# A change to a kernel

A Trainium2 kernel in raw Bass. Each change is traced through the code before it is run; then its result is given, and at the end why.

## The inputs

From the reference program:

~~~python
D_MODEL = 1024
BATCH = 1
SEQ = 256
DEPTH = 1
D_MIX = D_MODEL
D_LRU = D_MIX // 2
N_LRU_BLOCKS = 8
LRU_BLOCK = D_LRU // N_LRU_BLOCKS
CONV_WIDTH = 4
RG_C = 8.0
N_HEADS = 8
HEAD_DIM = (D_MIX - D_LRU) // N_HEADS
D_ATTN = N_HEADS * HEAD_DIM
ROT_DIM = HEAD_DIM // 4
ROPE_THETA = 500000.0
MOBA_BLOCK = 256
MOBA_TOPK = 3
Q_CHUNK = 8
MEM_LEN = 256
N_XHEADS = 4
XHEAD_DIM = D_MODEL // N_XHEADS
N_GROUPS = 4
EXPERTS_PER_GROUP = 8
N_EXPERTS = N_GROUPS * EXPERTS_PER_GROUP
EXPERT_TOPK = 2
D_FF_EXPERT = D_MODEL // 2
MOE_ROWS = 128
D_IN = 2 * D_LRU + 3 * D_ATTN
EPS = 1e-6
kernel_name = 'hymba_rglru_moba_hmoe_block'
~~~

The reference program's inputs, by name, type and shape:

~~~text
x: float32 [1, 256, 1024]
mem: float32 [1, 256, 1024]
norm_mix: float32 [1, 1024]
w_in: float32 [1, 1024, 2560]
conv_w: float32 [1, 4, 512]
conv_b: float32 [1, 512]
w_rg: float32 [1, 8, 64, 64]
b_rg: float32 [1, 512]
w_ig: float32 [1, 8, 64, 64]
b_ig: float32 [1, 512]
lru_lambda: float32 [1, 512]
norm_lru_out: float32 [1, 512]
norm_attn_out: float32 [1, 512]
w_out: float32 [1, 1024, 1024]
norm_cross: float32 [1, 1024]
norm_mem: float32 [1, 1024]
w_xq: float32 [1, 1024, 1024]
w_xkv: float32 [1, 1024, 2048]
w_xo: float32 [1, 1024, 1024]
norm_ffn: float32 [1, 1024]
w_router_group: float32 [1, 1024, 4]
b_router_group: float32 [1, 4]
w_router_expert: float32 [1, 1024, 32]
b_router_expert: float32 [1, 32]
w_gate_up: float32 [1, 32, 1024, 1024]
w_down: float32 [1, 32, 512, 1024]
norm_final: float32 [1024]
~~~

## The kernel

This version passes the check below. Parts that the changes do not touch are left out, as marked.

~~~python
from contextlib import ExitStack
import concourse.bass as bass
import numpy as np
from concourse import mybir
F32 = mybir.dt.float32
F32R = mybir.dt.float32r
I32 = mybir.dt.int32
ALU = mybir.AluOpType
ACT = mybir.ActivationFunctionType
AX = mybir.AxisListType
P = 128
D = 1024
S = 256
NH = S // P
KC = D // P
DL = 512
CT = DL // P
# ... lines 18 to 24 left out
EXPERTS = 32
PER_GROUP = EXPERTS // GROUPS
FF = 512
EPS = 1e-6
UNIT = 4096
# ... lines 30 to 35 left out
GELU_CUBE = 0.044715
EXPERT_UNITS = [(11, 7, 8), (10, 6, 9), (1, 2, 0), (3, 4, 5)]
STREAM = ["x_lru", "q", "k", "v", "g_lru", "xk0", "xk1", "out_lru", "out_attn", "xv0",
          "xq0", "xq1", "xv1", "xo0", "xo1"]
BY_COLUMNS = {"x_lru", "g_lru", "xk0", "xk1", "xq0", "xq1"}
HALVES = 2 * len(STREAM)
HALF = UNIT // 2
# ... lines 43 to 50 left out
PARAMS = {}
# ... lines 52 to 55 left out
N_PARAMS = sum(n for _, n in PARAMS.values())
N_ROUTES = GROUPS + EXPERTS
CONSTS = {}
for _name, _cols in (("ident", P), ("before", P), ("causal", S), ("ones", P), ("iota", EXPERTS),
                     ("cos", NH * HALF_ROT), ("sin", NH * HALF_ROT), ("power", 4)):
# ... lines 61 to 66 stand in the diff
        a, n = CONSTS[name]
        t[:, a:a + n] = value
    i = np.arange(P)
# ... lines 70 to 79 left out
    put("power", -0.5)
    return t
def lay_out_params(inputs):
# ... lines 83 to 88 stand in the diff
    blocks = np.zeros((P, 2, CT, P), np.float32)
    for n, name in enumerate(("w_rg", "w_ig")):
        w = np.asarray(inputs[name])[0]
# ... lines 92 to 94 left out
    return np.concatenate([router.reshape(KC, P, N_ROUTES).transpose(1, 0, 2).reshape(P, -1),
                           np.broadcast_to(bias, (P, N_ROUTES)), blocks.reshape(P, -1)], axis=1)
# ... lines 97 to 109 stand in the diff
JOBS += [(f"out{c}", 1) for c in (4, 5)] + [("ss", 1)] + [(f"out{c}", 1) for c in (2, 3, 6, 7)]
JOBS += [(f"Th{c}", 2) for c in (0, 1)] + [(f"xv{c}", 1) for c in (0, 1)] + [(f"Th{c}", 2) for c in (2, 3)]
JOBS += [(f"xq{c}", 1) for c in range(4)] + [("xv2", 1)]
# ... lines 113 to 124 left out
for _n, (_name, _parts) in enumerate(JOBS):
    _b = LATE.get(_name, _n % BANKS)
    BANK_OF[_name], FREED_BEFORE[_name] = _b, _reads[_b]
    _fills[_b] += 1
# ... lines 129 to 135 stand in the diff
        def sem(name):
            return ctx.enter_context(nc.semaphore(name))
        with (nc.sbuf_tensor("landing", [P, 2 * UNIT], F32) as landing,
              nc.sbuf_tensor("split_w", [P, 3 * UNIT], F32R) as split_w,
              nc.sbuf_tensor("split_act", [P, 2 * UNIT], F32R) as split_act,
# ... lines 141 to 143 left out
        ctab = sb("ctab", [P, N_CONSTS + N_PARAMS])
# ... lines 145 to 156 left out
        stat = sb("stat", [P, 64])
        soft = sb("soft", [P, 64])
        lru = sb("lru", [P, 32])
        flag = sb("flag", [P, 1], I32)
        psum = ctx.enter_context(nc.psum_tensor("psum", [P, BANKS, 512], F32))[:]
        def unit(u):
            return ring[:, u * UNIT:(u + 1) * UNIT]
# ... lines 164 to 170 left out
        def param(name, c=None):
            a, n = PARAMS[name]
            return ctab[:, a:a + n] if c is None else ctab[:, a + c:a + c + 1]
        def bank(b):
            return psum[:, b, :]
        def pb(job):
            return bank(BANK_OF[job])
# ... lines 178 to 183 left out
        gate_r = tiles(scratch(7, 1024, 1024))
        gate_i = tiles(scratch(7, 2048, 1024))
        gx = tiles(scratch(7, 3072, 1024))
        xraw = tiles(scratch(7, 0, 2048), KC)
        sqT = tiles(scratch(7, 1024, 2048), KC)
        PAD = S + CONV - 1
        xlp = tiles(scratch(8, 0, CT * PAD))
# ... lines 191 to 194 left out
        xkT = tiles(scratch(9, 0, 2048), KC)
        qkT = tiles(scratch(9, 2048, 2048), 2 * CT)
        mraw = tiles(scratch(10, 0, 2048), KC)
        memtok = tiles(scratch(10, 2048, 2048), NH)
        bcx, bcm = scratch(8, 3088, S), scratch(8, 3088 + S, S)
# ... lines 200 to 202 left out
        xv = tiles(scratch(10, 0, 2048), NH)
# ... lines 204 to 223 left out
        ms_ = pair(split_act, UNIT, KC)
        def raw(m, c):
            return landing[:, HALF * (m % RAW):HALF * (m % RAW) + HALF].rearrange("p (c t) -> p c t", c=c)
        def chunks_of(m):
            return KC if STREAM[m // 2] in BY_COLUMNS else CT
        def rt(n, m=EXPERTS):
            return small[:, 256 + 64 * n:256 + 64 * n + NH * m].rearrange("p (h e) -> p h e", h=NH)
        logit = small[:, 0:72].rearrange("p (h e) -> p h e", h=NH)
# ... lines 232 to 255 stand in the diff
        raw_loaded = [sem(f"raw_loaded{r}") for r in range(RAW)]
        w_hi, w_lo, w_lo_pool = sem("w_hi"), sem("w_lo"), sem("w_lo_pool")
        xT_loaded = [sem(f"xT_loaded{n}") for n in range(3)]
        w_first_loaded = [sem(f"w_first_loaded{n}") for n in range(2)]
# ... lines 260 to 266 stand in the diff
        router_loaded, bd_loaded = sem("router_loaded"), sem("bd_loaded")
        zeroed = sem("zeroed")
        dve_step, act_step, pool_step = sem("dve_step"), sem("act_step"), sem("pool_step")
        sumsq, meansq, rstd = sem("sumsq"), sem("meansq"), sem("rstd")
        sub_rstd = sem("sub_rstd")
        conv_done = sem("conv_done")
        lambda_abs, lambda_exp, lru_params = sem("lambda_abs"), sem("lambda_exp"), sem("lru_params")
# ... lines 274 to 293 left out
        ov_loaded, ov_gu, ov_tanh, ov_half, ov_hid = (
            sem("ov_loaded"), sem("ov_gu"), sem("ov_tanh"), sem("ov_half"), sem("ov_hid"))
# ... lines 296 to 302 left out
        ov_gu_w = [unit(u).rearrange("p (c n) -> p c n", c=CT) for u in (0, 1)]
        ov_down_w = unit(2).rearrange("p (c n) -> p c n", c=CT)
# ... lines 305 to 309 left out
        SS, MS, RS = 0, 16, 32
        SUB, FINAL = 8, 12
# ... lines 312 to 315 left out
        def await_fill(eng, job):
            eng.wait_ge(filled[BANK_OF[job]], FILLS[job])
        def await_read(eng, job):
            eng.wait_ge(freed[BANK_OF[job]], FREED_AFTER[job])
# ... lines 320 to 326 left out
        def await_half_used(eng, m):
            if LAST_JOB[m]:
                await_fill(eng, LAST_JOB[m])
            else:
                eng.wait_ge(half_used, sum(j is None for j in LAST_JOB[:m + 1]))
        block = ctx.enter_context(nc.Block())
        @block.sync
# ... lines 334 to 365 stand in the diff
                    load_expert(0, 0, 0)
                if m == MIXER_DONE_AT:
                    await_fill(sp, "out7")
# ... lines 369 to 371 left out
            await_split(sp, HALVES - 4)
            load_expert(2, 2, 0, (0,))
            await_fill(sp, "xs3")
            load_expert(1, 1, 0, (1,))
            for c in range(4):
                await_fill(sp, f"Txp{c}")
            load_expert(1, 1, 2, (1,))
            await_fill(sp, "xv3")
            load_expert(1, 1, 1)
            await_split(sp, HALVES - 3)
            load_expert(2, 2, 0, (1,))
            await_fill(sp, "xpv3")
            load_expert(1, 1, 0, (0,))
            load_expert(1, 1, 2, (0,))
            for side in range(2):
                await_split(sp, HALVES - 2 + side)
                load_expert(2, 2, 2, (side,))
            await_half_used(sp, HALVES - 3)
            load_expert(2, 2, 1)
            await_half_used(sp, HALVES - 2)
            load_expert(3, 3, 0)
            await_half_used(sp, HALVES - 1)
            load_expert(3, 3, 1)
            load_expert(3, 3, 2)
            with sp.Fori(1, BATCHES) as g:
                for j in range(BATCH):
                    for part in range(2):
                        for side in range(2):
                            sp.wait_ge(gu_used, 4 * BATCH * g + (4 * (j - BATCH) + 2 * part + side + 1))
                            load_expert(BATCH * g + j, j, part, (side,))
                    sp.wait_ge(y_done, BATCH * g + (j + 1 - BATCH))
                    load_expert(BATCH * g + j, j, 2)
            sp.wait_ge(gu_used, 4 * (EXPERTS - BATCH + 1))
            sp.dma_start(gain_final, norm_final.partition_broadcast(P)).then_inc(gain_loaded, 16)
            await_read(sp, "over")
            over = sp.value_load(flag[0:1, 0:1])
            with sp.If(over > 0):
                sp.wait_ge(scattered, NH * BATCHES)
# ... lines 410 to 418 stand in the diff
                    sp.dma_start(out_d[:, h, 512 * cb:512 * cb + 512], fin[:, h, 512 * cb:512 * cb + 512]
                                 ).then_inc(stored, 16)
            sp.wait_ge(stored, 2 * 16 * NH)
        @block.tensor
        def _(pe):
# ... lines 424 to 428 left out
            def end(ins, job):
                ins.then_inc(filled[BANK_OF[job]], 1)
# ... lines 431 to 468 left out
            def broadcast(job):
                b = begin(job)
                for h in range(NH):
                    i = mm(b[:, P * h:P * h + P], ones, diag[:, h], start=True, stop=True)
                end(i, job)
# ... lines 474 to 487 left out
            pe.wait_ge(early_loaded, 16)
            pe.wait_ge(diag_ready, 1)
# ... lines 490 to 495 stand in the diff
                for c in range(2):
# ... lines 497 to 506 left out
            for c in range(4):
                await_read(pe, f"Tqk{c}")
# ... lines 509 to 520 left out
            for n in range(HEADS):
                job, k = f"s1{2 * (n // 4) + n % 2}", n // 2 % 2
# ... lines 523 to 530 stand in the diff
            pe.wait_ge(snorm, 2)
# ... lines 532 to 545 left out
            for c in range(6):
                await_read(pe, f"Tp{c}")
            for h in range(NH):
                await_read(pe, f"v{h}")
# ... lines 550 to 719 left out
            await_read(pe, "over")
            over = pe.value_load(flag[0:1, 0:1])
            with pe.If(over > 0):
# ... lines 723 to 728 left out
                i.then_inc(ov_turned, 1)
# ... lines 730 to 736 stand in the diff
                            for k in range(KC):
                                i = mm(bank(GATHER + c), ov_x[:, k, P * h:P * h + P],
                                       ov_gu_w[k // CT][:, k % CT, 512 * c:512 * c + 512], start=k == 0, stop=k == KC - 1)
# ... lines 740 to 756 left out
        def _(act):
            steps = [0]
            def link(ins):
                steps[0] += 1
                ins.then_inc(act_step, 1)
                act.wait_ge(act_step, steps[0])
            def copy(dst, src, scale=1.0, bias=0.0):
                return nc.scalar.activation(dst, src, ACT.Identity, scale=scale, bias=bias)
            def release(ins, job):
                ins.then_inc(freed[BANK_OF[job]], 1)
            def split_hi(m):
# ... lines 768 to 770 left out
                copy(slot(m, chunks_of(m))[0], raw(m, chunks_of(m))).then_inc(w_hi, 1)
            def sum_squares(src, stage, halves=range(NH)):
                for h in halves:
                    col = SS + 2 * (stage - 1) + h
                    nc.scalar.activation(sq, src[:, h], ACT.Square, accum_out=stat[:, col:col + 1]
                                         ).then_inc(sumsq, 1)
                    act.wait_ge(sumsq, 2 * (stage - 1) + h + 1)
            def scaled(job, dst, col):
                await_fill(act, job)
                release(copy(dst, pb(job), stat[:, RS + col:RS + col + 1]), job)
            def turned_hi(prefix, dst, gain, cs=range(4)):
                for c in cs:
                    await_fill(act, f"{prefix}{c}")
                    for k in range(2):
                        i = copy(dst[0][:, 2 * c + k], pb(f"{prefix}{c}")[:, 256 * k:256 * k + 256],
                                 param(gain, 2 * c + k))
                    release(i, f"{prefix}{c}")
            def plain(job, dst, c=2):
# ... lines 789 to 794 stand in the diff
                if n == 0:
                    act.wait_ge(params_loaded, 16)
# ... lines 797 to 800 left out
                copy(hi[:, a:b], raw(0, KC)[:, a:b]).then_inc(w_hi_first if n < 2 else w_hi, 1)
# ... lines 802 to 807 left out
            act.wait_ge(lambda_abs, 1)
# ... lines 809 to 818 stand in the diff
            split_hi(5)
            split_hi(6)
            act.wait_ge(rstd, 1)
            for h in range(NH):
                scaled(f"q{h}", qk[:, h, 0:512], h)
            split_hi(7)
# ... lines 825 to 830 stand in the diff
                    await_fill(act, f"{gate}{c}")
                    for k in range(2):
                        t = 2 * c + k
                        release(nc.scalar.activation(dst[:, t], pb(f"{gate}{c}")[:, 256 * k:256 * k + 256], ACT.Tanh,
                                                     scale=0.5, bias=lru[:, 4 * n + t:4 * n + t + 1]), f"{gate}{c}")
            for c in range(2):
                await_read(act, f"rg{c}")
# ... lines 838 to 841 left out
            for t in range(CT):
                i = nc.scalar.activation(gate_r[:, t], gate_r[:, t], ACT.Tanh, scale=lru[:, 8 + t:9 + t],
                                         bias=lru[:, 8 + t:9 + t])
            i.then_inc(t2_ready, 1)
# ... lines 846 to 851 stand in the diff
                scaled(f"v{h}", v[:, h], h)
            for c in (0, 2):
# ... lines 854 to 861 stand in the diff
                    i = nc.scalar.activation(p[:, n], p[:, n], ACT.Exp, bias=soft[:, 8 * h + n:8 * h + n + 1],
                                             accum_out=soft[:, 16 + 8 * h + n:17 + 8 * h + n])
                i.then_inc(sexp, 1)
                if h == 0:
# ... lines 866 to 877 stand in the diff
            split_hi(15)
            split_hi(16)
            for c in range(2):
                await_fill(act, f"pv{c}")
# ... lines 882 to 891 left out
            split_hi(21)
# ... lines 893 to 899 stand in the diff
            split_hi(25)
            plain("xq2", xqT[:, 4:6])
            split_hi(26)
            act.wait_ge(xscale, 1)
            for h in range(NH):
                for c in range(2):
                    job = f"xs{2 * h + c}"
                    act.wait_ge(xmax, 2 * h + c + 1)
                    for k in range(2):
                        n = 2 * c + k
                        i = nc.scalar.activation(xp[:, h, n], pb(job)[:, 256 * k:256 * k + 256], ACT.Exp,
# ... lines 911 to 917 stand in the diff
            for c in range(4):
                plain(f"xpv{c}", ys_[0][:, 2 * c:2 * c + 2])
            split_hi(28)
            split_hi(29)
            def turned_tokens(c):
                await_fill(act, f"Tf{c}")
# ... lines 924 to 928 left out
            for h in range(NH):
                await_read(act, f"xo{2 + h}")
# ... lines 931 to 937 left out
            with act.Fori(0, BATCHES) as g:
                for j in range(BATCH):
# ... lines 940 to 947 left out
                    copy(hidT, bank(HY)[:, 256:256 + P]).then_inc(hidT_ready, 1)
# ... lines 949 to 953 left out
            await_read(act, "over")
            over = act.value_load(flag[0:1, 0:1])
            with act.If(over > 0):
                with act.Fori(0, EXPERTS) as e:
                    for h in range(NH):
                        n = NH * e + (h + 1)
                        act.wait_ge(ov_gu, n)
                        nc.scalar.activation(ov_th, bank(4), ACT.Tanh, scale=0.5).then_inc(ov_tanh, 1)
                        act.wait_ge(ov_hidT_done, n)
                        copy(ov_ht, bank(HY)).then_inc(ov_hidT, 1)
                act.wait_ge(ov_added, NH * EXPERTS + 1)
            for h in range(NH):
                act.wait_ge(scattered, NH * (BATCHES - 1) + h + 1)
                nc.scalar.activation(final_squares.rearrange("p (c n) -> p c n", c=2), psum[:, 2 * h:2 * h + 2, :], ACT.Square,
                                     accum_out=stat[:, SS + FINAL + h:SS + FINAL + h + 1]).then_inc(final_sq, 1)
                act.wait_ge(final_sq, h + 1)
# ... lines 970 to 976 stand in the diff
            def split_lo(m):
# ... lines 978 to 996 stand in the diff
                if part:
                    for c in range(2):
                        await_first_read(pool, f"pv{c}")
# ... lines 1000 to 1007 stand in the diff
            for stage in (3, 4):
                pool.wait_ge(meansq, stage)
                power(2 * (stage - 1), 2, rstd)
# ... lines 1011 to 1017 left out
        def _(dve):
            steps = [0]
            V = nc.vector
            def link(ins):
                steps[0] += 1
                ins.then_inc(dve_step, 1)
                dve.wait_ge(dve_step, steps[0])
            def release(ins, job):
                ins.then_inc(freed[BANK_OF[job]], 1)
# ... lines 1027 to 1029 left out
            def split_lo(m):
                dve.wait_ge(w_hi, m + 1)
                hi, lo = slot(m, chunks_of(m))
                V.tensor_tensor(lo, raw(m, chunks_of(m)), hi.bitcast(F32), ALU.subtract).then_inc(w_lo, 1)
            def mean_squares(stage):
                dve.wait_ge(sumsq, 2 * stage)
                mean(2 * (stage - 1), 2, D).then_inc(meansq, 1)
            def diagonals(stage):
                dve.wait_ge(rstd, stage)
                for h in range(NH):
                    col = RS + 2 * (stage - 1) + h
                    i = V.tensor_scalar(diag[:, h], ident, stat[:, col:col + 1], None, ALU.mult)
                i.then_inc(diag_ready, 1)
            def columns_scaled(job, dst, row):
# ... lines 1044 to 1052 stand in the diff
                for c in cs:
                    await_first_read(dve, f"{prefix}{c}")
# ... lines 1055 to 1058 left out
            def plain(job, dst, c=2):
                await_fill(dve, job)
                src = pb(job).rearrange("p (c t) -> p c t", c=c) if c else pb(job)
                release(V.tensor_copy(dst, src), job)
            hi, lo = slot(0, KC)
            dve.wait_ge(params_loaded, 16)
            for n, (a, b) in enumerate(FIRST_CHUNKS):
# ... lines 1066 to 1071 left out
                else:
                    dve.wait_ge(w_hi, 1)
# ... lines 1074 to 1085 stand in the diff
            columns_scaled("xl1", xlp[:, 2:4, CONV - 1:], bcx)
            split_lo(4)
            await_read(dve, "xl0")
            await_read(dve, "xl1")
            dve.wait_ge(zeroed, 1)
            conv_w, _ = PARAMS["conv_w"]
            def convolve(w):
                for t in range(CT):
                    tap = ctab[:, conv_w + CT * w + t:conv_w + CT * w + t + 1]
                    src = xlp[:, t, w:w + S]
# ... lines 1096 to 1101 left out
                else:
                    i.then_inc(conv_done, 1)
# ... lines 1104 to 1135 stand in the diff
            for h in range(NH):
                heads = qk[:, h].rearrange("p (n d) -> p n d", n=2 * HEADS)
# ... lines 1138 to 1148 left out
            for c in range(2):
                await_read(dve, f"ig{c}")
# ... lines 1151 to 1154 left out
            link(V.scalar_tensor_tensor(root, decay, 1.0, root, ALU.add, ALU.mult))
# ... lines 1156 to 1161 stand in the diff
            for t in range(CT):
                i = V.tensor_tensor_scan(xc[:, t], decay[:, t], root[:, t], 0.0, ALU.mult, ALU.add)
            i.then_inc(scanned, 1)
            for job, par in (("s0e", 0), ("s0o", 1)):
                await_fill(dve, job)
# ... lines 1167 to 1169 left out
            for job in ("s0e", "s0o"):
                await_read(dve, job)
            V.tensor_reduce(soft[:, 0:8], p0, AX.X, ALU.max, negate=True).then_inc(smax, 1)
            for c in range(4):
                await_fill(dve, f"s1{c}")
# ... lines 1175 to 1179 left out
            for c in range(4):
                await_read(dve, f"s1{c}")
            V.tensor_reduce(soft[:, 8:16], p1, AX.X, ALU.max, negate=True).then_inc(smax, 1)
            split_lo(13)
            def normalize(h, p):
                dve.wait_ge(sexp, h + 1)
                link(V.reciprocal(soft[:, 16 + 8 * h:24 + 8 * h], soft[:, 16 + 8 * h:24 + 8 * h]))
                V.tensor_tensor(p, p, soft[:, 16 + 8 * h:24 + 8 * h].unsqueeze(2).to_broadcast([P, HEADS, P * (h + 1)]),
# ... lines 1188 to 1197 stand in the diff
            V.scalar_tensor_tensor(ylru, gate_i, 0.5, xc, ALU.mult, ALU.mult).then_inc(ylru_ready, 1)
            dve.wait_ge(ylru_ready, 1)
            dve.wait_ge(ylru_hi, 1)
# ... lines 1201 to 1208 stand in the diff
            split_lo(15)
# ... lines 1210 to 1217 left out
            await_fill(dve, "ss")
# ... lines 1219 to 1221 left out
            def add_out(cb, part):
                for h in range(NH):
                    job = f"out{4 * cb + 2 * part + h}"
                    await_fill(dve, job)
                    if part:
                        await_read(dve, f"out{4 * cb + h}")
                    o = res[:, h, 512 * cb:512 * cb + 512]
                    col = RS + SUB + 2 * part + h
# ... lines 1230 to 1240 left out
            mean_squares(3)
# ... lines 1242 to 1248 stand in the diff
            split_lo(25)
            plain("xq3", xqT[:, 6:8])
            split_lo(26)
            dve.wait_ge(xscale, 1)
            for h in range(NH):
                for c in range(2):
                    job, col = f"xs{2 * h + c}", 32 + 4 * h + 2 * c
                    await_fill(dve, job)
# ... lines 1257 to 1261 left out
            for h in range(NH):
                for c in range(2):
                    await_read(dve, f"xs{2 * h + c}")
                r = soft[:, 40 + 4 * h:44 + 4 * h]
                link(V.reciprocal(r, r))
                V.tensor_tensor(xp[:, h], xp[:, h], r.unsqueeze(2).to_broadcast([P, XH, S]), ALU.mult).then_inc(xnorm, 1)
# ... lines 1268 to 1274 stand in the diff
                                        ys_[0][:, 2 * c:2 * c + 2].bitcast(F32), ALU.subtract), f"xpv{c}")
            split_lo(28)
            split_lo(29)
            def add_xo(cb):
                for h in range(NH):
                    job = f"xo{2 * cb + h}"
                    await_fill(dve, job)
                    o = res[:, h, 512 * cb:512 * cb + 512]
                    release(V.tensor_tensor(o, pb(job), o, ALU.add), job)
            def turned_tokens(c):
                await_fill(dve, f"Tf{c}")
# ... lines 1286 to 1295 left out
            dve.wait_ge(rstd, 4)
# ... lines 1297 to 1332 left out
            cand, pick1, pick2, picked, rest = (by_group(rt(n)) for n in range(1, 6))
# ... lines 1334 to 1401 left out
            with dve.If(many > 0):
# ... lines 1403 to 1415 left out
                with dve.Fori(0, EXPERTS) as e:
                    for h in range(NH):
                        n = NH * e + (h + 1)
                        dve.wait_ge(ov_tanh, n)
                        V.scalar_tensor_tensor(ov_th, ov_th, 1.0, bank(4), ALU.add, ALU.mult).then_inc(ov_half, 1)
# ... lines 1421 to 1427 left out
                dve.wait_ge(ov_added, NH * EXPERTS + 1)
            dve.wait_ge(gain_loaded, 16)
            for h in range(NH):
                dve.wait_ge(final_sq, h + 1)
                mean(FINAL + h, 1, D).then_inc(final_ms, 1)
                dve.wait_ge(final_rstd, h + 1)
                for cb in range(2):
                    n = slice(512 * cb, 512 * cb + 512)
# ... lines 1436 to 1449 stand in the diff
    args.append(nc.dram_tensor("out_0", (1, S, D), F32, kind="ExternalOutput").ap())
    block_kernel(nc, *args)
    r = run_bass_kernel_spmd(nc, [arrays], core_ids=[0])
    return r.results[0]["out_0"]
~~~

## The check

Each version is built for the chip and then run in the instruction-level simulator with its race detector on. The run must end, and the outputs must be finite and agree with the reference within bounds. A version can fail by a data race, a semaphore race, a deadlock, NaN or inf, wrong values, a read of memory that it has not written, or a refusal by the build. The simulator fills memory that was never written with NaN and refuses most reads of bytes that still belong to an earlier tile. The race detector takes semaphore waits and drains, with what follows from them, as order. Queue order serves between TensorE's matmuls and transposes, except in the row-tile case below; on another engine it does not order a compute instruction's write after an earlier compute instruction's read, whatever the distance. It also counts as data races, when nothing orders them, two engines on one PSUM bank and 32-partition quadrant, reads included; two matmuls from different row tiles of one tiling mode into one bank and quadrant; and two Pool instructions in which different Q7 cores both read or both write the same 16 partitions, the cores being counted from each operand's start partition. A wait on an engine's compute instruction covers its earlier compute instructions. Most reads of SBUF or PSUM bytes last written under another tensor's name are refused, padding included.

## Change 1, to the kernel above

~~~diff
--- before.py
+++ after.py
@@ -61,6 +61,7 @@
     CONSTS[_name] = (sum(n for _, n in CONSTS.values()), _cols)
 N_CONSTS = sum(n for _, n in CONSTS.values())
 FIRST_CHUNKS = ((0, 2), (2, 4), (4, KC))
+N_FIRST = N_PARAMS + P
 def constants():
     t = np.zeros((P, N_CONSTS), np.float32)
     def put(name, value):
@@ -83,6 +84,29 @@
     return np.concatenate([np.asarray(inputs[name]).reshape(n, P) for name, (_, n) in PARAMS.items()]).T
 def lay_out_turned(a):
     return np.asarray(a)[0].T.reshape(KC, P, S).transpose(1, 0, 2)
+def lay_out_dense(inputs):
+    def columns(name, a):
+        return np.asarray(inputs[name])[0].reshape(KC, P, -1).transpose(1, 0, 2)[:, :, a:a + 512]
+    source = {"x_lru": ("w_in", 0), "g_lru": ("w_in", 512), "q": ("w_in", 1024), "k": ("w_in", 1536), "v": ("w_in", 2048),
+              "xk0": ("w_xkv", 0), "xk1": ("w_xkv", 512), "xv0": ("w_xkv", 1024), "xv1": ("w_xkv", 1536),
+              "xq0": ("w_xq", 0), "xq1": ("w_xq", 512), "xo0": ("w_xo", 0), "xo1": ("w_xo", 512)}
+    t = np.zeros((HALVES, P, HALF), np.float32)
+    for m in range(HALVES):
+        name, part = STREAM[m // 2], m % 2
+        if name in ("out_lru", "out_attn"):
+            row = CT * (name == "out_attn")
+            block = columns("w_out", 512 * part)[:, row:row + CT, :]
+        elif name in BY_COLUMNS:
+            block = columns(*source[name])[:, :, 256 * part:256 * part + 256]
+        else:
+            block = columns(*source[name])[:, CT * part:CT * part + CT, :]
+        t[m] = block.reshape(P, HALF)
+    return t
+def lay_out_experts(inputs):
+    gate_up = np.asarray(inputs["w_gate_up"])[0].reshape(EXPERTS, 2, 2, 2, P, 2 * FF).transpose(0, 1, 2, 4, 3, 5)
+    down = np.asarray(inputs["w_down"])[0].reshape(EXPERTS, 2, 2, P, D).transpose(0, 1, 3, 2, 4)
+    return {"in_w_gate_up": np.ascontiguousarray(gate_up).reshape(EXPERTS, 2, 2, P, HALF),
+            "in_w_down": np.ascontiguousarray(down).reshape(EXPERTS, 2, P, HALF)}
 def lay_out_late(inputs):
     router = np.concatenate([np.asarray(inputs["w_router_group"])[0], np.asarray(inputs["w_router_expert"])[0]], axis=1)
     bias = np.concatenate([np.asarray(inputs["b_router_group"]), np.asarray(inputs["b_router_expert"])], axis=1)
@@ -97,13 +121,12 @@
 JOBS = []
 JOBS += [(f"xl{c}", 1) for c in range(2)]
 JOBS += [("bcx", 1)]
-JOBS += [(f"q{h}", 1) for h in range(2)] + [(f"k{h}", 1) for h in range(2)]
+JOBS += [(f"q{h}", 1) for h in range(2)] + [(f"k{h}", 1) for h in range(2)] + [("bcm", 1)]
 JOBS += [(f"rg{c}", 2) for c in range(2)] + [(f"ig{c}", 2) for c in range(2)]
 JOBS += [(f"v{h}", 1) for h in range(2)]
 JOBS += [(f"Tqk{c}", 1) for c in range(4)]
 JOBS += [(f"gl{c}", 1) for c in range(2)]
 JOBS += [("s0e", 1), ("s0o", 1)] + [(f"s1{c}", 1) for c in range(4)]
-JOBS += [("bcm", 1)]
 JOBS += [(f"xk{c}", 1) for c in range(4)]
 JOBS += [(f"Tp{c}", 1) for c in range(6)]
 JOBS += [(f"out{c}", 1) for c in (0, 1)] + [(f"pv{c}", 2) for c in range(2)]
@@ -129,7 +152,7 @@
     _reads[_b] += _parts
     FILLS[_name], FREED_AFTER[_name] = _fills[_b], _reads[_b]
 READS_IN_A = list(_reads)
-def block_kernel(nc, x, mem, x_turned, mem_turned, w_in, w_out, w_xq, w_xkv, w_xo, w_gate_up, w_down, norm_final, early, late, out):
+def block_kernel(nc, x, mem, x_turned, mem_turned, dense, w_gate_up, w_down, norm_final, early, late, out):
     with ExitStack() as ctx:
         def sb(name, shape, dt=F32):
             return ctx.enter_context(nc.sbuf_tensor(name, shape, dt))[:]
@@ -232,24 +255,8 @@
         x_in = x[0].rearrange("(h p) d -> p h d", p=P)
         mem_in = mem[0].rearrange("(h p) d -> p h d", p=P)
         out_d = out[0].rearrange("(h p) d -> p h d", p=P)
-        def columns(w, a):
-            return w[0].rearrange("(c p) n -> p c n", p=P)[:, :, a:a + 512]
         def half_source(m):
-            name, part = STREAM[m // 2], m % 2
-            if name in ("out_lru", "out_attn"):
-                row = CT * (name == "out_attn")
-                return columns(w_out, 512 * part)[:, row:row + CT, :]
-            if name in BY_COLUMNS:
-                return SOURCE[name][:, :, 256 * part:256 * part + 256]
-            return SOURCE[name][:, CT * part:CT * part + CT, :]
-        SOURCE = {
-            "x_lru": columns(w_in, 0), "g_lru": columns(w_in, 512), "q": columns(w_in, 1024),
-            "k": columns(w_in, 1536), "v": columns(w_in, 2048),
-            "xk0": columns(w_xkv, 0), "xk1": columns(w_xkv, 512),
-            "xv0": columns(w_xkv, 1024), "xv1": columns(w_xkv, 1536),
-            "xq0": columns(w_xq, 0), "xq1": columns(w_xq, 512),
-            "xo0": columns(w_xo, 0), "xo1": columns(w_xo, 512),
-        }
+            return dense[m].rearrange("p (c n) -> p c n", c=chunks_of(m))
         loaded = [[sem(f"loaded{u}_{side}") for side in range(2)] for u in range(UNITS)]
         filled = [sem(f"filled{b}") for b in range(BANKS)]
         freed = [sem(f"freed{b}") for b in range(BANKS)]
@@ -260,7 +267,8 @@
         x_hi, x_lo, w_hi_first, w_lo_first = sem("x_hi"), sem("x_lo"), sem("w_hi_first"), sem("w_lo_first")
         params_loaded, mT_loaded = sem("params_loaded"), sem("mT_loaded")
         diag_ready = sem("diag_ready")
-        m_hi, m_lo = sem("m_hi"), sem("m_lo")
+        lambda_rec = sem("lambda_rec")
+        m_normed, m_hi, m_lo = sem("m_normed"), sem("m_hi"), sem("m_lo")
         half_used = sem("half_used")
         x_loaded = [sem(f"x_loaded{h}") for h in range(NH)]
         mem_loaded, early_loaded = sem("mem_loaded"), sem("early_loaded")
@@ -334,32 +342,25 @@
         def _(sp):
             def load_expert(e, j, part, sides=range(2)):
                 u = EXPERT_UNITS[j][part]
-                if part < 2:
-                    src = w_gate_up[0, e].rearrange("(two c p) n -> two p c n", p=P, two=2)[part]
-                else:
-                    src = w_down[0, e].rearrange("(c p) n -> p c n", p=P)
+                src = w_gate_up[e, part] if part < 2 else w_down[e]
                 for side in sides:
-                    c = slice(CT // 2 * side, CT // 2 * side + CT // 2)
-                    sp.dma_start(unit(u).rearrange("p (c n) -> p c n", c=CT)[:, c], src[:, c]
-                                 ).then_inc(loaded[u][side], 16)
+                    sp.dma_start(unit(u)[:, HALF * side:HALF * side + HALF], src[side]).then_inc(loaded[u][side], 16)
             def load_half(m):
                 if m >= RAW:
                     await_split(sp, m - RAW)
                 sp.dma_start(raw(m, chunks_of(m)), half_source(m)).then_inc(raw_loaded[m % RAW], 16)
             for n, (a, b) in enumerate(FIRST_CHUNKS):
                 sp.dma_start(xraw[:, a:b], x_turned[:, a:b]).then_inc(xT_loaded[n], 16)
-                if n == 0:
-                    sp.dma_start(ctab[:, 0:N_PARAMS], early[:, 0:N_PARAMS]).then_inc(params_loaded, 16)
                 sp.dma_start(raw(0, KC)[:, a:b], half_source(0)[:, a:b]).then_inc((w_first_loaded + raw_loaded)[n], 16)
             load_half(1)
             for h in range(NH):
                 sp.dma_start(res[:, h], x_in[:, h]).then_inc(x_loaded[h], 16)
-            sp.dma_start(ctab[:, N_PARAMS:], early[:, N_PARAMS:]).then_inc(early_loaded, 16)
             load_half(2)
+            sp.dma_start(ctab[:, N_FIRST:], early[:, N_FIRST:]).then_inc(early_loaded, 16)
             load_half(3)
+            sp.dma_start(memtok, mem_in).then_inc(mem_loaded, 16)
             sp.dma_start(mraw, mem_turned).then_inc(mT_loaded, 16)
             sp.dma_start(bd.rearrange("p c n -> p (c n)"), late[:, (KC + 1) * N_ROUTES:]).then_inc(bd_loaded, 16)
-            sp.dma_start(memtok, mem_in).then_inc(mem_loaded, 16)
             sp.dma_start(latetab, late[:, 0:(KC + 1) * N_ROUTES]).then_inc(router_loaded, 16)
             for m in range(4, HALVES):
                 if m == UNIT_11_AT:
@@ -410,9 +411,12 @@
                 with sp.Fori(0, EXPERTS) as e:
                     sp.wait_ge(ov_added, NH * e + 1)
                     for part in range(2):
-                        sp.dma_start(ov_gu_w[part], w_gate_up[0, e].rearrange("(two c p) n -> two p c n", p=P, two=2)[part]
-                                     ).then_inc(ov_loaded, 16)
-                    sp.dma_start(ov_down_w, w_down[0, e].rearrange("(c p) n -> p c n", p=P)).then_inc(ov_loaded, 16)
+                        for side in range(2):
+                            sp.dma_start(ov_gu_w[part][:, 2 * side:2 * side + 2].rearrange("p c n -> p (c n)"),
+                                         w_gate_up[e, part, side]).then_inc(ov_loaded, 16)
+                    for side in range(2):
+                        sp.dma_start(ov_down_w[:, 2 * side:2 * side + 2].rearrange("p c n -> p (c n)"),
+                                     w_down[e, side]).then_inc(ov_loaded, 16)
             for h in range(NH):
                 for cb in range(2):
                     sp.wait_ge(final_out, 2 * h + cb + 1)
@@ -490,6 +494,8 @@
             broadcast("bcx")
             tokens_whole(2, ["q0", "q1"], xs_)
             tokens_whole(4, ["k0", "k1"], xs_)
+            pe.wait_ge(diag_ready, 2)
+            broadcast("bcm")
             pe.wait_ge(bd_loaded, 16)
             pe.wait_ge(conv_done, 1)
             for n, gate in enumerate(("rg", "ig")):
@@ -523,8 +529,6 @@
                 i = score(n, slice(P, S), slice(0, S), pb(job)[:, 256 * k:256 * k + 256])
                 if k:
                     end(i, job)
-            pe.wait_ge(diag_ready, 2)
-            broadcast("bcm")
             pe.wait_ge(m_lo, 1)
             for n in range(4):
                 channels(10 + n, f"xk{n}", ms_)
@@ -730,7 +734,7 @@
                 pe.wait_ge(ov_xT, 1)
                 mm(bank(GATHER)[0:1, 0:1], ident[0:1, 0:1], ident[0:1, 0:1], start=True, stop=True).then_inc(ov_added, 1)
                 with pe.Fori(0, EXPERTS) as e:
-                    pe.wait_ge(ov_loaded, 48 * e + 48)
+                    pe.wait_ge(ov_loaded, 96 * e + 96)
                     for h in range(NH):
                         n = NH * e + (h + 1)
                         for c in range(2):
@@ -789,6 +793,8 @@
                 await_fill(act, job)
                 src = pb(job).rearrange("p (c t) -> p c t", c=c) if c else pb(job)
                 release(copy(dst, src), job)
+            act.dma_start(ctab[:, 0:N_FIRST], early[:, 0:N_FIRST]).then_inc(params_loaded, 16)
+            nc.scalar.activation(stat[0:1, 63:64], stat[0:1, 62:63], ACT.Identity, scale=0.0)
             hi, _ = slot(0, KC)
             for n, (a, b) in enumerate(FIRST_CHUNKS):
                 act.wait_ge(xT_loaded[n], 16)
@@ -809,10 +815,6 @@
             nc.scalar.activation(lru[:, 12:16], lru[:, 12:16], ACT.Exp, scale=-1.0).then_inc(lambda_exp, 1)
             await_fill(act, "bcx")
             release(copy(bcx, pb("bcx")[:, 0:S]), "bcx")
-            act.wait_ge(mT_loaded, 16)
-            for k in range(KC):
-                i = copy(ms_[0][:, k], mraw[:, k], param("norm_mem", k))
-            i.then_inc(m_hi, 1)
             split_hi(4)
             act.wait_ge(mem_loaded, 16)
             sum_squares(memtok, 2)
@@ -825,6 +827,8 @@
             split_hi(8)
             for h in range(NH):
                 scaled(f"k{h}", qk[:, h, 512:], h)
+            await_fill(act, "bcm")
+            release(copy(bcm, pb("bcm")[:, 0:S]), "bcm")
             act.wait_ge(lru_params, 1)
             for n, (gate, dst) in enumerate((("rg", gate_r), ("ig", gate_i))):
                 for c in range(2):
@@ -846,6 +850,10 @@
             act.wait_ge(t2_ready, 1)
             nc.scalar.activation(root, gate_r, ACT.Sqrt, scale=0.25).then_inc(root_ready, 1)
             split_hi(9)
+            act.wait_ge(m_normed, 1)
+            for k in range(KC):
+                i = copy(ms_[0][:, k], mraw[:, k], param("norm_mem", k))
+            i.then_inc(m_hi, 1)
             split_hi(10)
             act.wait_ge(m_lo, 1)
             for h in range(NH):
@@ -854,8 +862,6 @@
                 plain(f"Tqk{c}", qkT[:, 2 * c:2 * c + 2])
             split_hi(11)
             split_hi(12)
-            await_fill(act, "bcm")
-            release(copy(bcm, pb("bcm")[:, 0:S]), "bcm")
             for h, p in enumerate((p0, p1)):
                 act.wait_ge(smax, h + 1)
                 for n in range(HEADS):
@@ -866,12 +872,14 @@
                     split_hi(13)
             act.wait_ge(gelu_arg, 1)
             nc.scalar.activation(gate_i, gate_r, ACT.Tanh, scale=GELU_IN).then_inc(gelu_tanh, 1)
+            plain("xk0", xkT[:, 0:2])
             split_hi(14)
             act.wait_ge(ylru_ready, 1)
             for t in range(CT):
                 i = copy(ys_[0][:, t], ylru[:, t], param("norm_lru_out", t))
             i.then_inc(ylru_hi, 1)
             nc.scalar.activation(sqT[:, 0:CT], ylru, ACT.Square).then_inc(ylru_squared, 1)
+            plain("xk2", xkT[:, 4:6])
             for c in (0, 2):
                 plain(f"Tp{c}", pTa[:, 2 * c:2 * c + 2])
             plain("Tp4", pTb[:, 0:4], 4)
@@ -893,7 +901,7 @@
             turned_hi("Th", hs_, "norm_cross", (2, 3))
             sum_squares(res, 3)
             split_hi(22)
-            scaled("xv0", xv[:, 0, 0:512], 2)
+            plain("xv0", xv[:, 0, 0:512], None)
             split_hi(23)
             plain("xq0", xqT[:, 0:2])
             split_hi(24)
@@ -911,7 +919,7 @@
                                                  scale=soft[:, 48 + h:49 + h], bias=soft[:, 32 + 4 * h + n:33 + 4 * h + n],
                                                  accum_out=soft[:, 40 + 4 * h + n:41 + 4 * h + n])
                     release(i, job)
-            scaled("xv2", xv[:, 0, 512:], 2)
+            plain("xv2", xv[:, 0, 512:], None)
             for c in (0, 2):
                 plain(f"Txp{c}", xpT[:, c // 2, 0:2])
             split_hi(27)
@@ -970,7 +978,11 @@
         @block.gpsimd
         def _(pool):
             nc.gpsimd.memset(xlp[:, :, 0:CONV - 1], 0.0).then_inc(zeroed, 1)
-            pool.wait_ge(early_loaded, 16)
+            steps = [0]
+            def link(ins):
+                steps[0] += 1
+                ins.then_inc(pool_step, 1)
+                pool.wait_ge(pool_step, steps[0])
             def power(col, n, done):
                 nc.gpsimd.tensor_tensor(stat[:, RS + col:RS + col + n], stat[:, MS + col:MS + col + n],
                                         const("power")[:, 0:n], ALU.pow).then_inc(done, 1)
@@ -978,19 +990,42 @@
                 pool.wait_ge(w_hi, m + 1)
                 hi, lo = slot(m, chunks_of(m))
                 nc.gpsimd.tensor_tensor(lo, raw(m, chunks_of(m)), hi.bitcast(F32), ALU.subtract).then_inc(w_lo_pool, 1)
-            for stage in (1, 2):
-                pool.wait_ge(meansq, stage)
-                power(2 * (stage - 1), 2, rstd)
+            G = nc.gpsimd
+            z, s, s2, ser = lru[:, 12:16], lru[:, 16:20], lru[:, 20:24], lru[:, 24:28]
+            pool.wait_ge(params_loaded, 16)
+            link(G.tensor_scalar(s2, param("lru_lambda"), -1.0, 0.0, ALU.mult, ALU.max))
+            link(G.tensor_tensor(z, s2, s2, ALU.add))
+            G.tensor_tensor(z, z, param("lru_lambda"), ALU.add).then_inc(lambda_abs, 1)
+            pool.wait_ge(early_loaded, 16)
+            pool.wait_ge(meansq, 1)
+            power(0, 2, rstd)
+            pool.wait_ge(lambda_rec, 1)
+            link(G.tensor_tensor(s, z, s, ALU.mult))
+            link(G.tensor_tensor(z, s, s, ALU.mult))
+            link(G.tensor_scalar(ser, z, 1.0 / 17, 1.0 / 15, ALU.mult, ALU.add))
+            for odd in (13, 11, 9, 7, 5, 3, 1):
+                link(G.tensor_tensor(ser, ser, z, ALU.mult))
+                link(G.tensor_scalar(ser, ser, 1.0 / odd, None, ALU.add))
+            link(G.tensor_tensor(ser, ser, s, ALU.mult))
+            link(G.tensor_scalar(ser, ser, 2.0, None, ALU.mult))
+            link(G.tensor_tensor(s, ser, s2, ALU.add))
+            link(G.tensor_scalar(lru[:, 8:12], s, 8.0 / 4, None, ALU.mult))
+            link(G.tensor_scalar(lru[:, 28:32], s, -8.0 / 2, None, ALU.mult))
+            link(G.tensor_scalar(lru[:, 0:4], param("b_rg"), 0.5, None, ALU.mult))
+            G.tensor_scalar(lru[:, 4:8], param("b_ig"), 0.5, None, ALU.mult).then_inc(lru_params, 1)
+            pool.wait_ge(meansq, 2)
+            power(2, 2, rstd)
             split_lo(6)
+            pool.wait_ge(mT_loaded, 16)
+            await_read(pool, "bcm")
+            G.tensor_tensor(mraw, mraw, bcm.unsqueeze(1).to_broadcast([P, KC, S]), ALU.mult).then_inc(m_normed, 1)
             split_lo(8)
             split_lo(10)
             pool.wait_ge(root_ready, 1)
             for c in range(2):
                 await_read(pool, f"gl{c}")
-            nc.gpsimd.tensor_tensor(gate_r, gx, gx, ALU.mult).then_inc(pool_step, 1)
-            pool.wait_ge(pool_step, 1)
-            nc.gpsimd.tensor_scalar(gate_r, gate_r, GELU_CUBE, 1.0, ALU.mult, ALU.add).then_inc(pool_step, 1)
-            pool.wait_ge(pool_step, 2)
+            link(nc.gpsimd.tensor_tensor(gate_r, gx, gx, ALU.mult))
+            link(nc.gpsimd.tensor_scalar(gate_r, gate_r, GELU_CUBE, 1.0, ALU.mult, ALU.add))
             nc.gpsimd.tensor_tensor(gate_r, gate_r, gx, ALU.mult).then_inc(gelu_arg, 1)
             split_lo(12)
             for part in range(2):
@@ -1000,8 +1035,7 @@
                 else:
                     pool.wait_ge(ylru_squared, 1)
                 t = CT * part
-                nc.gpsimd.tensor_tensor(sqT[:, t:t + 2], sqT[:, t:t + 2], sqT[:, t + 2:t + 4], ALU.add).then_inc(pool_step, 1)
-                pool.wait_ge(pool_step, 3 + part)
+                link(nc.gpsimd.tensor_tensor(sqT[:, t:t + 2], sqT[:, t:t + 2], sqT[:, t + 2:t + 4], ALU.add))
                 nc.gpsimd.tensor_tensor(sqT[:, t], sqT[:, t], sqT[:, t + 1], ALU.add).then_inc(squares_added, 1)
             await_read(pool, "ss")
             power(SUB, 4, sub_rstd)
@@ -1044,9 +1078,6 @@
                 await_fill(dve, job)
                 release(V.tensor_tensor(dst, pb(job).rearrange("p (c t) -> p c t", c=2),
                                         row.unsqueeze(1).to_broadcast([P, 2, S]), ALU.mult), job)
-            def scaled(job, dst, col):
-                await_fill(dve, job)
-                release(V.tensor_scalar(dst, pb(job), stat[:, RS + col:RS + col + 1], None, ALU.mult), job)
             def rest(dst, src, gain, hi):
                 return V.scalar_tensor_tensor(dst, src, gain, hi.bitcast(F32), ALU.mult, ALU.subtract)
             def turned_lo(prefix, dst, gain, cs=range(4)):
@@ -1074,12 +1105,12 @@
                 V.tensor_tensor(lo[:, a:b], raw(0, KC)[:, a:b], hi[:, a:b].bitcast(F32), ALU.subtract
                                 ).then_inc(w_lo_first if n < 2 else w_lo, 1)
             split_lo(1)
-            V.scalar_tensor_tensor(lru[:, 12:16], param("lru_lambda"), -1.0, param("lru_lambda"), ALU.mult, ALU.max
-                                   ).then_inc(lambda_abs, 1)
             mean_squares(1)
             split_lo(2)
-            dve.wait_ge(early_loaded, 16)
             diagonals(1)
+            dve.wait_ge(lambda_exp, 1)
+            link(V.tensor_scalar(lru[:, 16:20], lru[:, 12:16], 2.0, None, ALU.add))
+            V.reciprocal(lru[:, 16:20], lru[:, 16:20]).then_inc(lambda_rec, 1)
             split_lo(3)
             await_read(dve, "bcx")
             columns_scaled("xl0", xlp[:, 0:2, CONV - 1:], bcx)
@@ -1104,32 +1135,11 @@
             convolve(0)
             convolve(1)
             split_lo(5)
+            mean_squares(2)
+            diagonals(2)
             convolve(2)
             convolve(3)
-            mean_squares(2)
-            dve.wait_ge(lambda_exp, 1)
-            z, s, s2, ser = lru[:, 12:16], lru[:, 16:20], lru[:, 20:24], lru[:, 24:28]
-            link(V.tensor_scalar(s, z, 2.0, None, ALU.add))
-            link(V.reciprocal(s, s))
-            link(V.tensor_tensor(s, s, z, ALU.mult))
-            link(V.tensor_tensor(s2, s, s, ALU.mult))
-            link(V.tensor_scalar(ser, s2, 1.0 / 17, 1.0 / 15, ALU.mult, ALU.add))
-            for odd in (13, 11, 9, 7, 5, 3, 1):
-                link(V.tensor_tensor(ser, ser, s2, ALU.mult))
-                link(V.tensor_scalar(ser, ser, 1.0 / odd, None, ALU.add))
-            link(V.tensor_tensor(ser, ser, s, ALU.mult))
-            link(V.tensor_scalar(s2, param("lru_lambda"), -1.0, 0.0, ALU.mult, ALU.max))
-            link(V.scalar_tensor_tensor(s, ser, 2.0, s2, ALU.mult, ALU.add))
-            link(V.tensor_scalar(lru[:, 8:12], s, 8.0 / 4, None, ALU.mult))
-            link(V.tensor_scalar(lru[:, 28:32], s, -8.0 / 2, None, ALU.mult))
-            link(V.tensor_scalar(lru[:, 0:4], param("b_rg"), 0.5, None, ALU.mult))
-            V.tensor_scalar(lru[:, 4:8], param("b_ig"), 0.5, None, ALU.mult).then_inc(lru_params, 1)
-            dve.wait_ge(m_hi, 1)
-            for k in range(KC):
-                i = rest(ms_[1][:, k], mraw[:, k], param("norm_mem", k), ms_[0][:, k])
-            i.then_inc(m_lo, 1)
             split_lo(7)
-            diagonals(2)
             for name in ("q", "k"):
                 for h in range(NH):
                     await_read(dve, f"{name}{h}")
@@ -1156,6 +1166,10 @@
             link(V.tensor_tensor(root, root, gate_i, ALU.mult))
             for c in (1, 3):
                 plain(f"Tqk{c}", qkT[:, 2 * c:2 * c + 2])
+            dve.wait_ge(m_hi, 1)
+            for k in range(KC):
+                i = rest(ms_[1][:, k], mraw[:, k], param("norm_mem", k), ms_[0][:, k])
+            i.then_inc(m_lo, 1)
             split_lo(11)
             columns_scaled("gl0", gx[:, 0:2], bcx)
             columns_scaled("gl1", gx[:, 2:4], bcx)
@@ -1188,10 +1202,8 @@
                                 ALU.mult).then_inc(snorm, 1)
             normalize(0, p0)
             normalize(1, p1)
-            await_read(dve, "bcm")
-            columns_scaled("xk0", xkT[:, 0:2], bcm)
             split_lo(14)
-            columns_scaled("xk1", xkT[:, 2:4], bcm)
+            plain("xk1", xkT[:, 2:4])
             dve.wait_ge(scanned, 1)
             dve.wait_ge(gelu_tanh, 1)
             link(V.scalar_tensor_tensor(gate_i, gate_i, 1.0, gx, ALU.add, ALU.mult))
@@ -1201,8 +1213,7 @@
             for t in range(CT):
                 i = rest(ys_[1][:, t], ylru[:, t], param("norm_lru_out", t), ys_[0][:, t])
             i.then_inc(ylru_lo, 1)
-            columns_scaled("xk2", xkT[:, 4:6], bcm)
-            columns_scaled("xk3", xkT[:, 6:8], bcm)
+            plain("xk3", xkT[:, 6:8])
             for c in (1, 3):
                 plain(f"Tp{c}", pTa[:, 2 * c:2 * c + 2])
             plain("Tp5", pTb[:, 4:8], 4)
@@ -1242,7 +1253,7 @@
             split_lo(22)
             dve.wait_ge(rstd, 3)
             V.tensor_scalar(soft[:, 48:50], stat[:, RS + 4:RS + 6], XHD ** -0.5, None, ALU.mult).then_inc(xscale, 1)
-            scaled("xv1", xv[:, 1, 0:512], 3)
+            plain("xv1", xv[:, 1, 0:512], None)
             split_lo(23)
             split_lo(24)
             plain("xq1", xqT[:, 2:4])
@@ -1268,7 +1279,7 @@
             for c in (1, 3):
                 plain(f"Txp{c}", xpT[:, c // 2, 2:4])
             split_lo(27)
-            scaled("xv3", xv[:, 1, 512:], 3)
+            plain("xv3", xv[:, 1, 512:], None)
             for c in range(4):
                 await_first_read(dve, f"xpv{c}")
                 release(V.tensor_tensor(ys_[1][:, 2 * c:2 * c + 2], pb(f"xpv{c}").rearrange("p (c t) -> p c t", c=2),
@@ -1436,14 +1447,15 @@
                     V.scalar_tensor_tensor(fin[:, h, n], bank(ACC_BANKS[2 * h + cb]),
                                            stat[:, RS + FINAL + h:RS + FINAL + h + 1], gain_final[:, n],
                                            ALU.mult, ALU.mult).then_inc(final_out, 1)
-_WEIGHTS = ["w_in", "w_out", "w_xq", "w_xkv", "w_xo", "w_gate_up", "w_down", "norm_final"]
 def kernel(**inputs):
     import concourse.bacc as bacc
     from concourse.bass_utils import run_bass_kernel_spmd
     nc = bacc.Bacc("TRN2", target_bir_lowering=False, num_devices=1, dynamic_dma_scratch_size=1024)
     arrays = {f"in_{name}": np.ascontiguousarray(inputs[name]) for name in ["x", "mem"]}
     arrays |= {f"in_{name}_turned": np.ascontiguousarray(lay_out_turned(inputs[name])) for name in ["x", "mem"]}
-    arrays |= {f"in_{name}": np.ascontiguousarray(inputs[name]) for name in _WEIGHTS}
+    arrays["in_dense"] = lay_out_dense(inputs)
+    arrays |= lay_out_experts(inputs)
+    arrays["in_norm_final"] = np.ascontiguousarray(inputs["norm_final"])
     arrays["in_early"] = np.ascontiguousarray(np.concatenate([lay_out_params(inputs), constants()], axis=1))
     arrays["in_late"] = np.ascontiguousarray(lay_out_late(inputs))
     args = [nc.dram_tensor(name, a.shape, F32, kind="ExternalInput").ap() for name, a in arrays.items()]
~~~

### Trace

1. The hunks, in order.
- `N_FIRST = N_PARAMS + P`: the first `ctab` load now also covers `ident`.
- `lay_out_dense`, `lay_out_experts`: host layouts of weights, halves of `HALF` = 2048 columns.
- `JOBS`: `bcm` moves ahead of `rg`; banks of `rg`, `ig`, `v`, `Tqk`, `gl`, `s0`, `s1` shift by one.
- Signature, `half_source`: reads `dense[m]`.
- New semaphores `lambda_rec`, `m_normed`.
- SP: `load_expert` from the new layout; the params DMA leaves; `early_loaded` covers `ctab[:, N_FIRST:]`; overflow loads become six DMAs.
- PE: `bcm` broadcast earlier; `ov_loaded` wait 96 per expert.
- ACT: params DMA; new activation from `stat[0:1, 62:63]` into `stat[0:1, 63:64]`; `bcm` copy earlier; `ms_[0]` copy later, behind `m_normed`; `xk0`, `xk2`, `xv0`, `xv2` become `plain`.
- Pool: lambda series on `lru`; in-place `mraw * bcm`; `link` on `pool_step`.
- DVE: `lambda_rec` step; `diagonals(1)` loses its `early_loaded` wait; `diagonals(2)` earlier; `ms_[1]` later; `xk1`, `xk3`, `xv1`, `xv3` become `plain`.
- Host arrays.

2. The new ACT activation: `nc.scalar.activation(stat[0:1, 63:64], stat[0:1, 62:63], ACT.Identity, scale=0.0)`. Who writes `stat[0, 62]` before it? It is the second ACT instruction, after `act.dma_start(ctab[:, 0:N_FIRST], ...)`, which writes `ctab` only. No wait stands before it. The writers of `stat` use `SS, MS, RS = 0, 16, 32`: `sum_squares` writes `SS + 2*(stage-1) + h`, columns 0 to 7 for stages 1 to 4; `FINAL = 12` gives 12, 13; `power` writes `RS + col`, 32 to 39, 40 to 43 for `SUB`, and the final values sit at 44, 45. The `mean` body is left out, but `power` reads at `MS + col`, 16 to 29. Column 62 lies outside all of these.

3. Could a write elsewhere close it? The Pool stream opens with `memset(xlp[:, :, 0:CONV - 1], 0.0)`, which touches `xlp` only. A writer on another engine, in left-out lines, would need an ACT wait before the activation, and the printed lines between `plain` and `hi, _ = slot(0, KC)` hold none. The ACT body above it is helper definitions. So the read takes SBUF that nothing has written.

4. Does `scale=0.0` make it harmless? The Trainium skill, "ScalarE: Activation LUTs", states that an activation computes `func(scale * in + bias)`, so `in` is an operand that is read. The simulator fills unwritten memory with NaN, and 0 times NaN is NaN. No printed line reads column 63, so outputs are untouched. The check fails a version that reads memory it has not written, and this operand is such memory. It happens on every schedule, before any data has landed.

5. Build legality. A one-partition fp32 operand at partition 0 is element aligned. The ACT-issued DMA is a plain fp32 copy on HWDGE. Pool operands `lru`, `ctab`, `mraw`, `bcm` are all SBUF; `bcm` is `scratch(8, 3088 + S, S)`, not the PSUM bank. All span 128 partitions from partition 0, so each core keeps its own 16.

6. `ctab` split. `ident` is the first constant, P columns; `early` is params then constants, so `0:N_FIRST` is params plus `ident`. DVE waits `params_loaded, 16` at its start, which covers `ident` in `diagonals(1)`. `ones` lies past `N_FIRST`; PE keeps `pe.wait_ge(early_loaded, 16)`. Pool waits `early_loaded` before `power(0, 2, rstd)`, and DVE inherits that through `dve.wait_ge(rstd, stage)`, ahead of any use of `cos` or `sin`.

7. Lambda chain. Pool: `s2 = max(-λ, 0)`, `z = 2*s2`, `z = z + λ` = |λ|, each linked, then `lambda_abs`. ACT waits `lambda_abs`, writes exp(-|λ|) in place, `lambda_exp`. DVE waits it, writes `lru[:, 16:20]` = 1/(z+2), `lambda_rec`. Pool waits `lambda_rec`, then `s = z*s`, link, `z = s*s`, series, `2*ser + s2`. The overwrite of `z` follows DVE's read through `lambda_rec`. Same formula as before. No cycle: Pool reaches `rstd` 1 after `meansq` 1, DVE then passes `diagonals(1)` and needs only `lambda_exp`.

8. `pool_step`. Every increment now goes through `link`: 2 before `lambda_abs`, then 3 + 14 + 3 + 3 = 23, reaching 25; the gelu pair gives 27; the two `sqT` adds give 28 and 29. Each wait matches its own increment.

9. `diag` reuse. `diagonals(2)` overwrites `diag` that the `bcx` broadcast read; DVE has passed `await_read(dve, "bcx")`, which follows ACT's `await_fill(act, "bcx")`. Ordered. PE waits `diag_ready, 2` after `k1`; DVE reaches it after `split_lo(5)`, `sumsq` 4 (ACT, before `split_hi(5)`), and `rstd` 2 from Pool after `meansq` 2. `split_hi(5)` has its waits left out; PE halves 2 to 5 precede the `bcm` wait, so nothing printed loops.

10. `mraw` in place. Pool waits `mT_loaded` and `await_read(pool, "bcm")`, ACT's release on the copy. ACT waits `m_normed`, copies, `m_hi`; DVE waits `m_hi`, reads, `m_lo`; ACT waits `m_lo` before the `v` writes. On DVE the `m_hi` wait stands after `Tqk1`, `Tqk3`; ACT's `m_hi` comes before its `Tqk0`, `Tqk2`, and its `m_lo` wait before `scaled(f"v{h}")`. Does `m_lo` need something ACT gives later? PE issues `Tqk0` to `Tqk3` after `v0`, `v1`; banks follow `_n % BANKS`, six consecutive jobs, so the `Tqk` fills do not need the `v` banks freed. Whether DVE's earlier lines need more is in left-out lines. `LATE` is left out too.

11. Layouts. `gate_up` reshapes rows as part, side, chunk, partition: row = 512·part + 256·side + 128·c + p, the old `(two c p)` with `c` sliced by side. After the transpose each `[P, 2, 1024]` is 2048 columns, matching `unit(u)[:, HALF*side:]`. `down` has 512 rows = 2·2·128, same scheme. `dense`: 8×256 or 4×512 = 2048, as `chunks_of(m)`. Overflow: six DMAs × 16 = 96 per expert; e = 0 waits 96, e = 31 waits 3072; SP holds the next expert behind `ov_added`.

12. `xk`, `xv` as `plain`: the memory rstd now sits in `mraw` by token column, so the later scaling by `bcm` or `stat` is rightly dropped; each job keeps one release.

13. Weighing. The read of `stat[0:1, 62:63]` in steps 2 to 4 is certain, unconditioned and at the very start of the ACT stream. Possible hangs or races from the shifted banks rest on unprinted lines and would come later. Forecast: the run fails on a read of memory never written.

Verdict before the run: it reads memory that it has not written, or goes out of bounds (chance of passing: 15 in 100).

### Result

The version read memory that it had not written, or went out of bounds.

~~~text
RuntimeError: Attempt to read data for sbuf tensor stat (id: 20) accessed memory that's uninitialized
~~~

## Trying a fix

Steps 2 to 4 found this fault. The refused `stat` bytes are `stat[0:1, 62:63]`, the input of the new `ACT.Identity`. A repair can write column 62 and order that write before the read. Pool's opening stream is free, and its `zeroed` increment can cover both memsets.

~~~diff
--- before.py
+++ after.py
@@ -795,4 +795,5 @@
                 release(copy(dst, src), job)
             act.dma_start(ctab[:, 0:N_FIRST], early[:, 0:N_FIRST]).then_inc(params_loaded, 16)
+            act.wait_ge(zeroed, 1)
             nc.scalar.activation(stat[0:1, 63:64], stat[0:1, 62:63], ACT.Identity, scale=0.0)
             hi, _ = slot(0, KC)
@@ -978,4 +979,5 @@
         @block.gpsimd
         def _(pool):
+            nc.gpsimd.memset(stat[0:1, 62:63], 0.0)
             nc.gpsimd.memset(xlp[:, :, 0:CONV - 1], 0.0).then_inc(zeroed, 1)
             steps = [0]
~~~

Pool writes column 62 before the memset that increments `zeroed`, so ACT's wait covers both and the read finds zero. Pool waits on nothing before it, so the new wait cannot deadlock. The count stays 1 for the DVE wait, and no memory is added. What remains is a second fault hidden behind the first, in the moved `bcm` and `m_normed` work or the shifted banks; the printed order looks sound, but some waits are left out. Chance of passing: 80 in 100.

The patched version passed the check.

The run confirms that a write of column 62 ahead of the activation, ordered by `zeroed`, removes the refusal, and that no second fault follows; the patched version was not run on a chip. It cures the fault with slightly more order than the read needs: the early activation stays but now waits for both Pool memsets, of which it needs only the first. No other printed line needs the same mending.

## Why change 1 failed

The rule comes from the check: an activation on float32 operands may read only bytes that some earlier, ordered write has filled. A factor of zero does not lift it here, since the float32 operand is still read. Before the change ACT's printed stream opened with `act.wait_ge(xT_loaded[n], 16)`, a wait for loaded data, and had no such dummy read in front of it.

On a chip the instruction would put zero into `stat[0, 63]`, or possibly NaN if the stale bytes happen to be NaN or infinite, and no printed line reads that column, so likely only the checker objects; this is not run.

The trace in hindsight. Steps 2 to 4 decided it, by the real cause. One detail is false: step 7 calls all three opening Pool instructions "each linked", but only the first two go through `link`; the add of `lru_lambda` carries `lambda_abs` alone, as step 8's count of 2 has it. Nothing in the verdict rests on it. Step 2 inferred the `mean` columns and the final `power` columns 44, 45 from the printed lines that read them, since the lines that write them are left out. Steps 9 and 10 rested on left-out `split_hi` waits, on `LATE` and on the unprinted `BANKS`; step 10's "the `Tqk` fills do not need the `v` banks freed" assumed both. Step 4's claim that column 63 is unread covers printed lines only. The patched version keeps the shifted banks, the Pool lambda chain, the `mraw` scaling and the new layouts, so those doubts close in the simulator. The trace named no second fault.

To carry over. When a change adds an instruction, even a dummy one whose result is not used, check that its input bytes have a writer that is ordered before it; a zero `scale` does not stop a float32 operand from being read.
